# A change to a kernel

A Trainium2 kernel in Tile. Each change is traced through the code before it is run; then its result is given, and at the end why.

## The inputs

From the reference program:

~~~python
D_MODEL = 1024
BATCH = 1
SEQ = 512
DEPTH = 1
HEAD_DIM = 64
MEM_LEN = 256
NORM_EPS = 1e-6
NEG = -1e30
SCALE = HEAD_DIM ** -0.5
A_HEADS = 4
A_CONFIGS = ((128, 1), (512, 4), (2048, 16))
B_HEADS = 4
SB_BLOCK = 128
C_HEADS = 4
C_KV_HEADS = 2
C_WINDOW = 128
D_HEADS = 4
MOBA_BLOCK = 256
MOBA_TOPK = 3
MOBA_QCHUNK = 16
BAND_BLOCK = 128
REL_BUCKETS = 32
REL_MAX_DIST = 2048
A_BIAS_LO = 0
C_BIAS_LO = A_HEADS
D_BIAS_LO = A_HEADS + C_HEADS
REL_HEADS = A_HEADS + C_HEADS + D_HEADS
X_HEADS = 4
X_HEAD_DIM = 64
X_W = X_HEADS * X_HEAD_DIM
X_SCALE = X_HEAD_DIM ** -0.5
D_FF = 4 * D_MODEL
A_W = A_HEADS * HEAD_DIM
B_W = B_HEADS * HEAD_DIM
C_QW = C_HEADS * HEAD_DIM
C_KVW = C_KV_HEADS * HEAD_DIM
D_W = D_HEADS * HEAD_DIM
IN_WIDTH = 3 * A_W + 3 * B_W + C_QW + 2 * C_KVW + 3 * D_W
MIX_WIDTH = A_W + B_W + C_QW + D_W
DEPTH_2 = 2
CTX_LEN = 256
GRID_W = 64
A_WIDTH = 512
A_GROUPS = 4
CHUNK = 128
B_HEADS_2 = 8
B_QK_DIM = 64
B_V_DIM = 2 * B_QK_DIM
Q_BLOCK = 128
CONV_W = 3
def setup_inputs(seed=0):
    out = dict(first_inputs(seed))
    for name, value in second_inputs(seed + 1).items():
        if name != "x":
            out[name + "_2"] = value
    return out
def setup_inputs(seed=0):
    import zlib
    import numpy as np
    out = dict(_drawn_inputs(seed))
    spreads = {}
    factors = {'g_group': 3.155,
     'sinks': 8.0,
     'g_cross': 8.0,
     'g_mem': 8.0,
     'g_mlp': 3.232,
     'norm1_g_2': 4.537,
     'norm2_g_2': 19.636,
     'sgu_ln_g_2': 52.279,
     'sgu_b_2': 52.221,
     'q_norm_g_2': 31.46,
     'k_norm_g_2': 33.232,
     'lam_q1_2': 3.578,
     'lam_k1_2': 200.0,
     'lam_q2_2': 6.678,
     'lam_k2_2': 200.0,
     'subln_g_2': 200.0,
     'ffn_conv_b_2': 19.925}
    for name, (base, spread) in spreads.items():
        noise = np.random.default_rng([zlib.crc32(name.encode()), seed]).standard_normal(out[name].shape)
        drawn = base * np.exp(spread * noise) if base else spread * noise
        out[name] = __import__('jax').numpy.asarray(drawn.astype(out[name].dtype))
    for name, factor in factors.items():
        out[name] = (out[name] * factor).astype(out[name].dtype)
    return out
~~~

## The kernel

This version passes the check below. Parts that the changes do not touch are left out, as marked.

~~~python
import copy
import heapq
import math
from contextlib import ExitStack
import numpy as np
import concourse.bass as bass
import concourse.tile as tile
from concourse import mybir
F32 = mybir.dt.float32
F32R = mybir.dt.float32r
AF = mybir.ActivationFunctionType
ALU = mybir.AluOpType
AX = mybir.AxisListType
PSUM = bass.MemoryType.PSUM
DRAM = bass.MemoryType.DRAM
P = 128
D = 1024
KT = 8
S = 512
CT = 256
EPS = 1e-6
NEG = -1e30
DEPTH_2 = 2
LAM_INIT = [0.8 - 0.6 * math.exp(-0.3 * l) for l in range(DEPTH_2)]
GELU_C = math.sqrt(2.0 / math.pi)
BIG = 2.0 ** 60
NEVER = 1e9
BASE = {'c0': 10.8, 'sq': 3.5, 'sc': 1.62, 'sm': 5.5, 'ln': 6.5, 'sv': 2.5, 'nrm': 3.7, 'pow': 2.5, 'mm': 0.8, 'qk': 8.0, 'tp': 1.0, 'pair': 5.57, 'soft': 7.5, 'at': 1.5, 'av': 8.47, 'sub': 8.78, 'tk': 1.5, 'tkf': 1.3, 'lnj': 0.3, 'tph': 0.3, 'nh': 0.8, 'ms': 2.0, 'nb': 6.0, 'xq': 1.0, 'rb': 1.3, 'tps': 1.5, 'ahead': 90}
TUNE = {0: {'ahead': 62, 'mm': 0.74, 'nh': 1.57, 'rb': 2.18, 'sq': 2.94}, 1: {'ahead': 103, 'sc': 1.75, 'sub': 8.08, 'tk': 1.24, 'tkf': 1.2}, 2: {'ms': 1.66, 'nh': 0.71, 'qk': 3.25, 'rb': 1.44, 'tk': 1.05, 'tkf': 1.29, 'tp': 0.92, 'xq': 0.98}, 3: {'ahead': 71, 'tk': 1.38, 'tkf': 0.91}, 4: {'ahead': 148, 'at': 1.62, 'av': 7.79, 'mm': 0.79, 'sub': 7.87, 'tk': 2.1, 'tkf': 1.68, 'tph': 0.36}, 5: {'ahead': 125, 'ms': 3.1, 'nb': 5.44, 'pow': 1.6, 'sq': 4.51, 'tp': 0.57}}
def flat(ap):
    return ap.rearrange("p a b -> p (a b)")
def T_S(st):
    return st.T / S
class Stream:
    def __init__(self, kern, T, which):
        self.k, self.T, self.nt, self.which, self.wh = kern, T, T // P, which, None
class Kern:
    def __init__(self, tc, I, out, ctx):
        self.tc, self.nc, self.I, self.out, self.ctx = tc, tc.nc, I, out, ctx
        self.uid = self.seq = 0
        self.c_mm = 0.2135 / 512
        self.lat_us = dict(BASE)
        self.chain, self.last_pe, self.spent = False, None, 0.0
        self.pe_log = []
    def nm(self, s):
        self.uid += 1
        return f"{s}_{self.uid}"
    def pool(self, stack, name, space=None, side="left"):
        kw = {"side": side} if space is None else {"space": space}
        if space != DRAM:
            kw["reuse_waits"] = "tile"
        return stack.enter_context(self.tc.tile_pool(name=self.nm(name), bufs=1, **kw))
    def pe(self, ins):
        self.pe_log.append(ins.ins.name)
        if self.chain:
            if self.last_pe is not None:
                self.follow(ins, self.last_pe)
            self.last_pe = ins.ins.name
        return ins
    def load(self, dst, src, ahead=None):
        ins = self.nc.sync.dma_start(dst, src)
        ahead = ahead or self.lat_us["ahead"]
# ... lines 63 to 71 stand in the diff
        return self.pe(self.nc.tensor.matmul(out, lhsT, rhs, **k))
    def tr(self, out, *a, **k):
        self.spent += math.prod(out.shape[1:]) * self.c_mm * 2
        return self.pe(self.nc.tensor.transpose(out, *a, **k))
    def after(self, delay, fn, res=(), need=()):
        flag = []
        self.seq += 1
        heapq.heappush(self.pend, (self.clock + delay, self.seq, fn, res, need, flag))
        return flag
    def run_due(self):
        ran = False
        while self.pend and self.pend[0][0] <= self.clock:
            due, sq, fn, res, need, flag = heapq.heappop(self.pend)
            t = max([r[0] for r, _ in res], default=0.0) if all(need) else NEVER
            if t > self.clock:
                heapq.heappush(self.pend, (t if t < NEVER else self.clock + 0.2, sq, fn, res, need, flag))
                continue
            self.spent = 0.0
            fn()
            self.clock += self.spent
            for r, hold in res:
                r[0] = self.clock + hold
                r.sort()
            flag.append(1)
            ran = True
        return ran
    def run(self, streams, share=None, chain=False, tune=None):
        self.clock, self.pend, self.chain, self.last_pe = 0.0, [], chain, None
        self.lat_us.update(BASE)
        self.lat_us.update(TUNE.get(tune, {}))
        for r in self.res:
            r[:] = [0.0] * len(r)
        n = len(streams)
        done, wait, spent = [False] * n, [None] * n, [0.0] * n
        while not all(done) or self.pend:
            self.run_due()
            live = [k for k in range(n) if not done[k] and (wait[k] is None or wait[k]())]
            if not live:
                assert self.pend or not all(done)
                nxt = [self.pend[0][0]] if self.pend else []
                self.clock = max(self.clock + 0.25, min(nxt)) if nxt and all(done) else self.clock + 0.25
                continue
            k = min(live, key=lambda k: spent[k] / share[k]) if share else live[0]
            wait[k] = None
            self.spent = 0.0
            try:
                wait[k] = next(streams[k])
            except StopIteration:
                done[k] = True
            spent[k] += self.spent
            self.clock += self.spent
        self.chain = False
        return spent + [self.clock]
    def wchunk(self, st, src):
        nc = self.nc
        if len(src.shape) == 3:
            src = src.rearrange("p a b -> p (a b)")
        elif len(src.shape) == 4:
            src = src.rearrange("p a b c -> p (a b c)")
        total, F = src.shape[1], st.wF
        pieces = []
        for o in range(0, total, F):
            n = min(F, total - o)
            raw = st.wpool.tile([P, F], F32, tag=st.wtag + "r", bufs=st.wbufs[0], name=self.nm("wr"))
            self.load(raw[:, :n], src[:, o:o + n])
            hl = st.wh() if st.wh else st.wpool.tile([P, 2, F], F32R, tag=st.wtag + "h", bufs=st.wbufs[1], name=self.nm("wh"))
# ... lines 138 to 145 left out
        mm = self.mm
# ... lines 147 to 153 left out
        mm = self.mm
# ... lines 155 to 162 left out
    def proj_x(self, ps, W, X, i, N):
        mm = self.mm
        sl = slice(i * P, (i + 1) * P)
        n = len(X)
        for j, x in enumerate(X):
            wh, wl = W(j * N, N)
            mm(ps, x[:, 0, sl], wh, start=j == 0, stop=False)
            mm(ps, x[:, 0, sl], wl, start=False, stop=False)
            mm(ps, x[:, 1, sl], wh, start=False, stop=j == n - 1)
# ... lines 172 to 175 left out
    def rstd_b(self, st, xs, width, mid=None):
# ... lines 177 to 187 left out
        yield self.when(st.r_tp)
        ps = st.ps_tp()
        for i in range(nt):
            self.mm(ps[:, 2 * i:2 * i + 2], acc[:, i * P:(i + 1) * P], self.ones[:, :2], start=True, stop=True)
        self.hold(st.r_tp, lt["tp"])
# ... lines 193 to 200 left out
        yield self.when(st.r_tp)
        pb = st.ps_tp()
        for i in range(nt):
            self.mm(pb[:, i * P:(i + 1) * P], rs[:, i:i + 1].to_broadcast([P, P]), self.ident, start=True, stop=True)
        self.hold(st.r_tp, len(xs) * lt["rb"] * T / S + 1)
# ... lines 206 to 228 left out
    def square(self, st, sums, k, x, sl, j, scale=1.0):
# ... lines 230 to 232 left out
        for o in range(sl.start, sl.stop, w):
# ... lines 234 to 239 left out
    def norm_half(self, st, hf, sums, xs, H, gain, shift, r1=None):
        nc, lt = self.nc, self.lat_us
        w, nt = st.T // 2, st.nt // 2
        sl = slice(hf * w, hf * w + w)
        yield self.pause(lt["sq"] - 1.5)
        yield self.when(st.r_tp)
        ps = st.ps_tp()
        for k, (acc, *last) in enumerate(sums):
            for i in range(nt):
                c, o = 2 * (k * nt + i), i * P
                self.mm(ps[:, c:c + 2], acc[:, sl.start + o:sl.start + o + P], self.ones[:, :2], start=True, stop=False)
                self.mm(ps[:, c:c + 2], last[hf][:, o:o + P], self.ones[:, :2], start=False, stop=True)
        self.hold(st.r_tp, lt["tp"])
        two = len(sums) == 2
# ... lines 254 to 263 left out
        yield self.when(st.r_tp)
        pb = st.ps_tp()
# ... lines 266 to 268 left out
        self.hold(st.r_tp, lt["nb"])
        for j, x in enumerate(xs):
            t = st.th()
            nc.vector.scalar_tensor_tensor(t, x[:, sl], gain(j), pb[:, :w], ALU.mult, ALU.mult)
            nc.scalar.activation(H[j][:, 0, sl], t, AF.Identity, bias=shift(j), scale=1.0)
            if j % 2:
                nc.scalar.activation(t, t, AF.Identity, bias=shift(j), scale=1.0)
                nc.gpsimd.tensor_tensor(H[j][:, 1, sl], t, H[j][:, 0, sl].bitcast(F32), op=ALU.subtract)
            else:
                nc.vector.scalar_tensor_tensor(H[j][:, 1, sl], t, shift(j), H[j][:, 0, sl].bitcast(F32),
                                               ALU.add, ALU.subtract)
            if two and j == 3:
                t = st.th()
                nc.scalar.activation(t, pb[:, w:2 * w], AF.Copy)
                nc.scalar.dma_start(r1[:, sl], t)
        yield
    def tail(self, st, X, weights, A, update, norm):
        T, w = st.T, st.T // 2
        for n in range(KT - st.keep):
            ps = st.ps_mm()
# ... lines 289 to 293 left out
        for hf in range(2):
            sl = slice(hf * w, hf * w + w)
            for n, W in zip(range(KT - st.keep, KT), Ws):
                ps = st.ps_mm()[:, :w]
                self.proj_t(ps, W, [a[:, :, sl] for a in A])
                update(n, ps, sl)
                self.square(st, norm["sums"], 0, X[n], sl, n)
# ... lines 301 to 303 left out
        nc, I = self.nc, self.I
# ... lines 305 to 317 left out
    def make_bias(self, st, ap):
        nc, I = self.nc, self.I
# ... lines 320 to 322 left out
        for a, b in ((0, 512), (512, w)):
# ... lines 324 to 327 left out
            ps = st.ps_mm()
# ... lines 329 to 337 left out
    def bias_turn(self, st, ap, r, width):
        t = ap.tile([P, 512], F32, tag="bias", bufs=2, name=self.nm("bias"))
        ps = st.ps_mm()
# ... lines 341 to 343 left out
    def block1_proj(self, st, es):
        nc, I = self.nc, self.I
# ... lines 346 to 351 left out
        with ExitStack() as e2:
            xp = self.pool(e2, "xin")
            sp = st.ps_tp()
# ... lines 355 to 375 left out
        def stat():
# ... lines 377 to 382 left out
            self.after(lt["pow"], spread, [(st.r_tp, lt["tp"] + 1.0)])
        def spread():
            pb = st.ps_tp()
# ... lines 386 to 392 left out
        def proj_pair(ci, scale=1.0):
            t = bp.tile([P, 2, 512], F32, tag="b4", bufs=6, name=self.nm("qk"))
            out = []
            for a in range(2):
                W = early.pop(ci + a, None) or self.wchunk(st, I["w1t"][ci + a])
                ps = st.ps_mm()
# ... lines 399 to 407 left out
        def proj_v(ci):
            t = bp.tile([P, 4, 256], F32, tag="b4", bufs=6, name=self.nm("v"))
            W = self.wchunk(st, I["w1v"][ci])
            for i in range(4):
                ps = st.ps_mm()
# ... lines 413 to 425 left out
        tp = st.ps_tp()
        for i in range(4):
            self.tr(tp[:, i * P:(i + 1) * P], ckv[:, 1, i * P:(i + 1) * P], self.ident)
        nc.scalar.activation(cv, tp.rearrange("p (i c) -> p i c", c=P), AF.Copy)
# ... lines 430 to 438 left out
        R["av"] = yield from proj_v(0)
    def block1_attn(self, st, ap):
        nc, I = self.nc, self.I
# ... lines 442 to 446 left out
        pair = {}
# ... lines 448 to 459 left out
        def opener(pr):
            if "yt" not in pr:
                pr["yt"] = st.ps_av()
            return pr["yt"]
        def finish(pr, m, t):
            y = pr["y"] = ap.tile([P, S], F32, tag="y", bufs=st.yb, name=self.nm("y"))
            nc.scalar.activation(y, pr["yt"], AF.Copy)
            if t == 1:
                group_norm(m, [pair[m, 0]["y"], y])
            else:
                pair[m, 0]["y"] = y
        def group_norm(m, ys):
# ... lines 472 to 480 left out
            def stat():
                ps = st.ps_tp()
# ... lines 483 to 487 left out
                self.after(lt["pow"], spread, [(st.r_tp, lt["tp"] + lt["tps"])])
            def spread():
                pb = st.ps_tp()
# ... lines 491 to 501 left out
            self.after(lt["nrm"], stat, [(st.r_tp, lt["tp"])])
        normed = []
        def softmax_head(m, t, q, k, v, off, T, width, sink=None):
# ... lines 505 to 507 left out
            pr = pair.setdefault((m, t), {})
            for i in range(4):
# ... lines 510 to 512 left out
                yield when(st.r_mm)
                ps = st.ps_mm()
                self.mm(ps[:, :n], qs[qo:qo + 64, i * P:(i + 1) * P], ks[ko:ko + 64, lo:lo + n], start=True, stop=True)
                hold(st.r_mm, self.spent + lt["sc"])
# ... lines 517 to 528 left out
                def turn(i=i, lo=lo, n=n, s=s, pv=vflags[-1], vf=(vf := [])):
                    tp = st.ps_tp()
                    for j in range(n // P):
                        self.tr(tp[:, j * P:(j + 1) * P], s[:, j * P:(j + 1) * P], self.ident)
                    pt = ap.tile([P, 512], F32, tag="pt", bufs=2, name=self.nm("pt"))
                    nc.scalar.activation(pt[:, :n], tp[:, :n], AF.Copy)
                    def values():
                        yt = opener(pr)
# ... lines 537 to 539 left out
                        if off and i == 3:
                            finish(pr, m, t)
                    self.after(lt["at"], lambda: (values(), vf.append(1)), [(st.r_av, 1.0 if off and i == 3 else 0)],
                               [pv] + (norms[-1:] if off and i == 3 and t else []))
                slots.append(self.after(lt["sm"], turn, [(st.r_tp, lt["tp"])], [slots[-1] if slots else [1], vflags[-2]]))
                vflags.append(vf)
                yield
        def stick_head(t, q, k, v, off):
# ... lines 548 to 550 left out
            pr = pair.setdefault((1, t), {})
# ... lines 552 to 556 left out
            for j in range(4):
# ... lines 558 to 560 left out
                yield when(st.r_mm)
                ps = st.ps_mm()
                self.mm(ps[:, :n], ks[ko:ko + 64, j * P:(j + 1) * P], qs[qo:qo + 64, j * P:S], start=True, stop=True)
                hold(st.r_mm, self.spent + lt["sc"])
# ... lines 565 to 570 left out
            for j in range(4):
# ... lines 572 to 575 left out
                self.follow(ln, last.ins.name)
# ... lines 577 to 582 left out
            def cum(j):
                n = S - j * P
                c = st.ps_tp()
# ... lines 586 to 597 left out
            def values():
                yt = opener(pr)
# ... lines 600 to 603 left out
                if off:
                    finish(pr, 1, t)
            n0 = len(zfree)
            for j in range(4):
                slots.append(self.after(lt["ln"] + lt["lnj"] * j, lambda j=j: cum(j), [(st.r_tp, lt["tp"] + 0.4)],
# ... lines 609 to 617 left out
        def branch(m, q, k, v, row0, width, sink):
            r = self.bias_load(ap, row0, width)
            for h in range(4):
                yield when(st.r_mm)
                T = self.bias_turn(st, ap, r, width)
                hold(st.r_mm, self.spent + 0.8)
# ... lines 624 to 632 left out
        yield from branch(0, heads_of(R["aq"]), heads_of(R["ak"]), R["av"], 0, S, False)
# ... lines 634 to 640 left out
    def block1_cross(self, st, ap):
        nc, I, lt = self.nc, self.I, self.lat_us
# ... lines 643 to 652 left out
        for n in range(KT):
# ... lines 654 to 656 left out
            ps = st.ps_mm()
# ... lines 658 to 665 left out
        for a in range(2):
            hl = self.wchunk(st, I["wxq"][a])
            ps = st.ps_mm()
# ... lines 669 to 681 left out
        def turn(i, o, h, yt, s):
            tp = st.ps_tp()
            for j in range(2):
                self.tr(tp[:, j * P:(j + 1) * P], s[:, j * P:(j + 1) * P], self.ident)
            pt = ap.tile([P, CT], F32, tag="pt", bufs=3, name=self.nm("pt"))
            nc.scalar.activation(pt, tp[:, :CT], AF.Copy)
            vflags.append(self.after(lt["at"], lambda: values(i, o, h, yt, pt), (), [vflags[-1]]))
        for hp in range(2):
            yt = st.ps_av()
            for h in (2 * hp, 2 * hp + 1):
                o = 64 * (h % 2)
                for i in range(4):
                    if len(slots) >= 4:
                        yield lambda f=slots[-4]: bool(f)
                    yield self.when(st.r_mm)
                    ps = st.ps_mm()
                    self.mm(ps[:, :CT], q[o:o + 64, hp, i * P:(i + 1) * P], kx[o:o + 64, hp, :], start=True, stop=True)
                    self.hold(st.r_mm, 2.0)
# ... lines 700 to 706 left out
                    slots.append(self.after(lt["sm"], lambda i=i, o=o, h=h, yt=yt, s=s: turn(i, o, h, yt, s),
                                            [(st.r_tp, lt["tp"])], slots[-1:]))
# ... lines 709 to 711 left out
        for a in range(2):
            hl = self.wchunk(st, I["wxo"][a])
            for nn in range(4):
                ps = st.ps_mm()
# ... lines 716 to 720 left out
    def block1_mlp(self, st):
        nc, I = self.nc, self.I
# ... lines 723 to 729 left out
        for G in (7, 7, 6, 6, 6):
# ... lines 731 to 734 left out
            for n in range(lo, lo + G):
                hl = self.wchunk(st, I["w1up"][n])
                ps = st.ps_mm()
# ... lines 738 to 745 left out
            for n in range(KT):
                hl = self.wchunk(st, I["w1down"][n, :, lo:lo + G, :])
                ps = st.ps_mm()
# ... lines 749 to 761 left out
    def mem_kv(self, st):
        nc, I = self.nc, self.I
# ... lines 764 to 772 left out
        for a in range(2):
            hl = self.wchunk(st, I["wxk"][a])
            ps = st.ps_mm()
# ... lines 776 to 779 left out
        for i in range(2):
            ps = st.ps_mm()
# ... lines 782 to 797 left out
        cp, I, L = self.cpool, self.I, self.lay[l]
# ... lines 799 to 803 left out
    def ada(self, st, l, ap, n0=0, n1=24):
        nc, I = self.nc, self.I
# ... lines 806 to 811 left out
        for n in range(n0, n1):
            yield self.when(st.r_mm)
            ps = st.ps_mm()[:, :256]
# ... lines 815 to 821 left out
            row = ap.tile([P, 256], F32, tag="row", bufs=1, name=self.nm("row"))
            nc.scalar.activation(row, ps, AF.Copy)
            self.hold(st.r_mm, 1.0)
            yield
            yield self.pause(1.0)
            yield self.when(st.r_tp)
            pm = st.ps_tp()
            for b in range(2):
                self.mm(pm[:, 2 * b:2 * b + 2], row[:, b * P:(b + 1) * P], self.sel, start=True, stop=True)
            self.hold(st.r_tp, 0.8)
# ... lines 832 to 842 left out
    def layer_params(self, l):
        nc, I = self.nc, self.I
# ... lines 845 to 852 left out
        pr = self.mpool.tile([P, 2, 64], F32, tag="lampr", name=self.nm("lampr"))
        nc.vector.tensor_tensor(pr, lv[:, 0:2, :], lv[:, 2:4, :], ALU.mult)
        nc.vector.tensor_reduce(dd[:, 0:2], pr, AX.X, ALU.add)
# ... lines 856 to 871 left out
        for nme, sc in (("q", 0.125), ("k", 1.0)):
            gt = bc(nme + "g", 64, f"{nme}g{l}")
            if sc != 1.0:
                nc.vector.tensor_scalar(gt, gt, sc, None, op0=ALU.mult)
# ... lines 876 to 883 left out
        nc, I = self.nc, self.I
# ... lines 885 to 919 left out
                nc.vector.tensor_tensor(a5(t2)[:, :, hf, :], a5(src)[:, :, 1 - hf, :], a5(sn)[:, :, hf, :], ALU.mult)
            nc.vector.tensor_tensor(t1, t1, t2, ALU.add)
        nc.vector.tensor_tensor(v4(t1), v4(t1), ss[:, 8:12].unsqueeze(2).to_broadcast([P, 4, 64]), ALU.mult)
        return t1
    def pause(self, us):
        t = self.clock + self.spent + us
        return lambda: self.clock >= t
    def when(self, r):
        return lambda: r[0] <= self.clock
    def hold(self, r, us):
        r[0] = self.clock + self.spent + us
        r.sort()
    def proj_tok(self, st, W, H, i, sinks):
        yield self.when(st.r_mm)
        ps = st.ps_mm()[:, :256]
        self.proj_x(ps, W, H, i, 256)
        w = 256 // len(sinks)
        for k, t in enumerate(sinks):
            self.nc.scalar.activation(t, ps[:, k * w:(k + 1) * w], AF.Copy)
        self.hold(st.r_mm, self.lat_us["mm"])
        yield
    def turn_split(self, st, src, hi, lo):
        nc = self.nc
        n = src.shape[1] // P
        tp = st.ps_tp()
        for j in range(n):
            self.tr(tp[:, j * P:(j + 1) * P], src[:, j * P:(j + 1) * P], self.ident)
        t = tp[:, :n * P].rearrange("p (j t) -> p j t", t=P)
        nc.scalar.activation(hi, t, AF.Copy)
        nc.vector.tensor_tensor(lo, t, hi.bitcast(F32), ALU.subtract)
    def keys_values(self, st, l, H, ap):
        nc, I = self.nc, self.I
        T, nt, lt = st.T, st.nt, self.lat_us
        gains = self.lay[l]["kg"][:, None, :].to_broadcast([P, 4, 64])
        flags = []
        for c in range(4):
            KS = ap.tile([P, 2, 2, T], F32R, tag="KS", bufs=1, name=self.nm("KS"))
            W = self.wchunk(st, I["wk1"][c])
            for i in range(nt):
                if flags:
                    yield lambda f=flags[-1 if i == 0 else max(-2, -len(flags))]: bool(f)
                t = ap.tile([P, 256], F32, tag="ts", bufs=2, name=self.nm("ts"))
                yield from self.proj_tok(st, W, H, i, [t])
                t = self.qk_tok(st, l, t, i, ap, gains)
                def later(t=t, i=i, KS=KS, c=c):
                    sl = slice(i * P, (i + 1) * P)
                    self.turn_split(st, t, KS[:, 0, :, sl], KS[:, 1, :, sl])
                    if i == nt - 1:
                        for hh in range(2):
                            nc.scalar.dma_start(self.kd[l][2 * c + hh], KS[:, :, hh, :].bitcast(F32))
                flags.append(self.after(lt["qk"], later, [(st.r_tp, lt["tp"])]))
            V = ap.tile([P, nt, 256], F32, tag="V", bufs=2, name=self.nm("V"))
            W = self.wchunk(st, I["winv"][l, 10 + c])
            for i in range(nt):
                yield from self.proj_tok(st, W, H, i, [V[:, i, :]])
            for hh in range(2):
                nc.scalar.dma_start(self.vd[l][2 * c + hh], V[:, :, hh * P:(hh + 1) * P])
        yield lambda: bool(flags[-1])
    def attention(self, st, l, H, ap):
        nc, I = self.nc, self.I
        L, lt = self.lay[l], self.lat_us
        T, nt = st.T, st.nt
        lat = st.which == 0
        nk = T + CT if lat else T
        nkt = nk // P
        kd, vd = self.kd[l], self.vd[l]
# ... lines 986 to 992 stand in the diff
            V = {}
            for h in range(8):
                g = G[h]
                if h > 1:
                    yield lambda h=h: bool(G[h - 2]["scored"])
                KQ = g["KQ"] = ap.tile([P, 2, 2, nk], F32R, tag="KQ", bufs=2, name=self.nm("KQ"))
                if lat:
                    nc.gpsimd.dma_start(KQ[:, :, 0, T:], kd[h])
                W = self.wchunk(st, I["winv"][l, 2 + h])
                for i in range(nt):
                    if len(flags) >= st.tpb:
                        yield lambda f=flags[-st.tpb]: bool(f)
                    t = ap.tile([P, 256], F32, tag="ts", bufs=st.tsb, name=self.nm("ts"))
                    yield from self.proj_tok(st, W, H, i, [t])
                    t = self.qk_tok(st, l, t, i, ap, gains)
                    def later(t=t, i=i, KQ=KQ, h=h):
                        sl = slice(i * P, (i + 1) * P)
                        self.turn_split(st, t, KQ[:, 0, :, sl], KQ[:, 1, :, sl])
                        if not lat and i == nt - 1:
                            nc.scalar.dma_start(kd[h], KQ[:, :, 0, :].bitcast(F32))
                    f = self.after(lt["qk"], later, [(st.r_tp, lt["tp"] + lt["tph"])])
                    flags.append(f)
                    g["f"].append(f)
                if h % 2 == 0:
                    if h > 0:
                        yield lambda h=h: bool(G[h - 2]["done"])
                    for k in range(2):
                        V = G[h + k]["V"] = ap.tile([P, nkt, P], F32, tag="V", bufs=3, name=self.nm("V"))
                        if lat:
                            self.load(V[:, nt:, :], vd[h + k])
                    W = self.wchunk(st, I["winv"][l, 10 + h // 2])
                    for i in range(nt):
                        yield from self.proj_tok(st, W, H, i, [G[h]["V"][:, i, :], G[h + 1]["V"][:, i, :]])
                    for k in range(2):
                        G[h + k]["ready"] = True
                        if not lat:
                            nc.scalar.dma_start(vd[h + k], G[h + k]["V"])
        turns, vflags, yflags = [[1]], [[1]], [[1]]
        def attend():
            for h in range(8):
                g = G[h]
                yield lambda g=g: len(g["f"]) == nt and all(g["f"]) and "ready" in g
                t0 = self.clock + lt["tp"]
                yield lambda t0=t0: self.clock >= t0
                for i in range(nt):
                    if len(turns) > st.ppb - 2:
                        yield lambda f=turns[2 - st.ppb]: bool(f)
                    yield (lambda: sum(t <= self.clock for t in st.r_pair) > 1 - lat)
                    turns.append(unit(h, i, g))
                    for _ in range(2 - lat):
                        self.hold(st.r_pair, lt["pair"] * nk / 768)
                    yield
                g["scored"].append(1)
            yield lambda: all(g["end"] for g in G)
        def unit(h, i, g):
            sl = slice(i * P, (i + 1) * P)
            KQ = g["KQ"]
            if i == 0:
                g["dh"] = self.small()
# ... lines 1052 to 1065 stand in the diff
            else:
                for a in range(2):
                    nc.vector.tensor_reduce(sm[:, a:a + 1], sc[a], AX.X, ALU.max, negate=True)
            nc.vector.tensor_tensor(sm[:, 0:1], sm[:, 0:1], L["lnk"], ALU.add)
            p0 = ap.tile([P, nk], F32, tag="pp", bufs=st.ppb, name=self.nm("p0"))
            p1 = ap.tile([P, nk], F32, tag="pp", bufs=st.ppb, name=self.nm("p1"))
            nc.scalar.activation(p0, sc[0], AF.Exp, bias=sm[:, 0:1], scale=1.0, accum_out=dh[:, i:i + 1])
            nc.scalar.activation(p1, sc[1], AF.Exp, bias=sm[:, 1:2], scale=1.0, accum_out=sm[:, 2:3])
            nc.vector.reciprocal(sm[:, 3:4], sm[:, 2:3])
            nc.vector.scalar_tensor_tensor(sm[:, 4:5], dh[:, i:i + 1], L["nlam"], sm[:, 3:4], ALU.mult, ALU.mult)
            nc.vector.scalar_tensor_tensor(p0, p1, sm[:, 4:5], p0, ALU.mult, ALU.add)
            at, turned, vf, pv = [], [], [], vflags[-1]
            def turn(b, w):
                if b == 0:
                    at.append(ap.tile([P, nkt, P], F32, tag="at", bufs=st.atb, name=self.nm("at")))
                tp = st.ps_tp()
                for j in range(w):
                    self.tr(tp[:, j * P:(j + 1) * P], p0[:, (b + j) * P:(b + j + 1) * P], self.ident)
                nc.scalar.activation(at[0][:, b:b + w, :], tp[:, :w * P].rearrange("p (j t) -> p j t", t=P), AF.Copy)
                if b + w < nkt:
                    self.after(0, lambda: turn(b + w, min(4, nkt - b - w)), [(st.r_tp, lt["tp"])])
                else:
                    turned.append(1)
                    self.after(lt["at"], lambda: (values(), vf.append(1)), [(st.r_av, lt["av"] if i == nt - 1 else 0)],
                               [pv, ysl] if i == nt - 1 else [pv])
            def values():
                if i == 0:
                    g["o"] = st.ps_av()
                for j in range(nkt):
                    self.mm(g["o"][:, sl], at[0][:, j, :], g["V"][:, j, :], start=j == 0, stop=j == nkt - 1)
                st.r_at[-1] = self.clock
                st.r_at.sort()
                if i == nt - 1:
                    g["done"].append(1)
                    sub_norm()
            def sub_norm():
                o, sm = g["o"], self.small()
                y = ap.tile([P, T], F32, tag="sl", bufs=1, name=self.nm("ysl"))
                for m in range(nt):
                    ms = slice(m * P, (m + 1) * P)
                    nc.scalar.activation(y[:, ms], o[:, ms], AF.Square, accum_out=sm[:, m:m + 1])
                nc.vector.tensor_tensor(dh[:, 4:4 + nt], dh[:, :nt], dh[:, :nt], ALU.mult)
                nc.vector.tensor_scalar(dh[:, 4:4 + nt], dh[:, 4:4 + nt], EPS, 1e-37, op0=ALU.mult, op1=ALU.max)
                nc.vector.scalar_tensor_tensor(sm[:, 4:4 + nt], sm[:, :nt], 1.0 / P, dh[:, 4:4 + nt], ALU.mult, ALU.add)
                nc.gpsimd.tensor_tensor(sm[:, 8:8 + nt], sm[:, 4:4 + nt], self.mhalf[:, :nt], op=ALU.pow)
                nc.vector.tensor_tensor(dh[:, 8:8 + nt], dh[:, :nt], sm[:, 8:8 + nt], ALU.mult)
                nc.vector.scalar_tensor_tensor(sm[:, 12:12 + nt], dh[:, 8:8 + nt], 2.0 ** -60.5, sm[:, 8:8 + nt],
                                               ALU.is_gt, ALU.mult)
                for m in range(nt):
                    ms = slice(m * P, (m + 1) * P)
                    nc.vector.scalar_tensor_tensor(y[:, ms], o[:, ms], sm[:, 12 + m:13 + m], L["gsub"], ALU.mult, ALU.mult)
                def turn_y():
                    tp = st.ps_tp()
                    for m in range(nt):
                        self.tr(tp[:, m * P:(m + 1) * P], y[:, m * P:(m + 1) * P], self.ident)
                    nc.scalar.activation(y, tp[:, :T], AF.Copy)
                    nc.scalar.dma_start(st.yd[:, h, :], y)
                    g["end"].append(1)
                self.after(lt["sub"], turn_y, [(st.r_tp, lt["tp"])])
            self.after(lt["soft"], lambda: turn(0, min(4, nkt)), [(st.r_tp, lt["tp"]), (st.r_at, NEVER)], [turns[-1]])
            vflags.append(vf)
            ysl = yflags[-1]
            if i == nt - 1:
                yflags.append(g["end"])
            return turned
        return attend(), project()
    def gelu2(self, st, pool, ps, out, n):
# ... lines 1133 to 1139 left out
    def take(self, st, n):
        def f():
            if st.r_mm[0] > self.clock:
                return False
            st.r_mm[0] = self.clock + 24 * n * self.c_mm * self.lat_us["tkf"] + self.lat_us["tk"]
            st.r_mm.sort()
            return True
        return f
    def mixer_a(self, st, l, H, mp, sp):
        nc, I = self.nc, self.I
# ... lines 1150 to 1163 left out
        for g in range(2):
            if g:
                W = self.wchunk(st, I["winv"][l, g])
            for i in range(nt):
                yield self.take(st, 256)
                ps = st.ps_mm()[:, :256]
# ... lines 1170 to 1180 left out
        for g in range(4):
            W = self.wchunk(st, I["wint"][l, g])
            yield self.take(st, T)
            ps = st.ps_mm()[:, :T]
# ... lines 1185 to 1189 left out
            pm = st.ps_mm()[:, :T]
# ... lines 1191 to 1202 left out
    def mixer_c(self, st, l, H, mp):
        nc, I = self.nc, self.I
# ... lines 1205 to 1208 left out
        def proj(n):
            yield self.take(st, T)
            ps = st.ps_mm()[:, :T]
# ... lines 1212 to 1232 left out
    def mixer_gate(self, st, l, H, mp, M, b, Y):
        nc, I = self.nc, self.I
        T = st.T
        first = not M
        for n in range(KT):
            yield self.take(st, T)
            ps = st.ps_mm()[:, :T]
# ... lines 1240 to 1244 left out
            ps = st.ps_mm()[:, :T]
# ... lines 1246 to 1253 left out
    def mixer_sum(self, st, l, H, M):
        nc, I = self.nc, self.I
        L = self.lay[l]
        T, w = st.T, st.which
        with ExitStack() as es:
# ... lines 1259 to 1269 left out
            for n0 in range(0, KT, st.gtb):
                ns = range(n0, min(KT, n0 + st.gtb))
                gs = []
                for n in ns:
                    ps = st.ps_mm()[:, :T]
# ... lines 1275 to 1279 left out
                for n, gt in zip(ns, gs):
                    W = self.wchunk(st, I["wb"][l, n])
                    ps = st.ps_mm()[:, :T]
# ... lines 1283 to 1293 left out
    def mixer_b(self, st, l, H, M):
        nc, I = self.nc, self.I
# ... lines 1296 to 1300 left out
        for n in range(KT):
# ... lines 1302 to 1304 left out
            ps = st.ps_mm()[:, :T]
# ... lines 1306 to 1310 left out
    def dense_tail(self, st, l, Mh):
        nc, I = self.nc, self.I
# ... lines 1313 to 1315 left out
        with ExitStack() as es:
# ... lines 1317 to 1331 left out
            def add(gate):
                def f(n, ps, sl):
                    nc.vector.scalar_tensor_tensor(X[n][:, sl], ps, L[gate][:, n, 0:1], X[n][:, sl], ALU.mult, ALU.add)
# ... lines 1335 to 1340 left out
            held = {ci: st.ps_mm() for ci in first}
            for hf in range(2):
                sl = slice(hf * (T // 2), (hf + 1) * (T // 2))
                for ci, W in zip(first, Ws):
                    self.proj_t(held[ci][:, sl], W, [h[:, :, sl] for h in H])
                    yield
            lo = 0
            for k, G in enumerate((7, 8, 7)):
                hid = []
                for n in range(lo, lo + G):
                    uv = []
                    for b in range(2):
                        ci = n + 22 * b
                        ps = held.pop(ci, None)
                        if ps is None:
                            ps = st.ps_mm()
# ... lines 1357 to 1374 left out
                else:
                    for n in range(KT):
                        ps = st.ps_mm()
# ... lines 1378 to 1387 left out
    def ffn(self, st, l):
        nc, I = self.nc, self.I
# ... lines 1390 to 1395 left out
        with ExitStack() as es:
            fp = self.pool(es, "ffn", side=st.side)
            lo = 0
            for G in (8, 7, 7):
                hid = []
                for n in range(lo, lo + G):
                    uv = []
                    for b in range(2):
                        ci = n + 22 * b
                        ps = st.ps_mm()[:, :T]
# ... lines 1406 to 1417 left out
                for n in range(KT):
                    hl = self.wchunk(st, I["wdown"][l, n, :, lo:lo + G, :])
                    ps = st.ps_mm()[:, :T]
# ... lines 1421 to 1433 left out
def build(tc, I, out, parts=("b1", "ctx", "l0", "l1"), dbg=None):
    nc = tc.nc
    with ExitStack() as ctx:
# ... lines 1437 to 1451 left out
        lat = Stream(K, S, 0)
        cs = Stream(K, CT, 1)
        lat.side, cs.side = "left", "right"
        lat.xd = K.dpool.tile([P, KT, S], F32, tag="xd", name="xd")
        lat.yd = K.dpool.tile([P, KT, S], F32, tag="yd", name="yd")
        cs.yd = K.dpool.tile([P, KT, CT], F32, tag="ydc", name="ydc")
        cs.xd = K.dpool.tile([P, KT, CT], F32, tag="xdc", name="xdc")
        lat.atb, lat.tkb, lat.tsb, lat.tpb, lat.ppb, lat.fub, lat.fhb, lat.gtb, lat.ub, lat.y4b = 1, 4, 3, 3, 4, 8, 10, 8, 3, 4
        cs.atb, cs.tkb, cs.tsb, cs.tpb, cs.ppb, cs.fub, cs.fhb, cs.gtb, cs.ub, cs.y4b = 1, 4, 2, 2, 3, 6, 8, 3, 3, 4
        lat.pb, lat.yb, cs.adb = 4, 3, 2
        lat.t1b, cs.t1b = 4, 3
# ... lines 1463 to 1466 left out
        lat.keep = 4
# ... lines 1468 to 1480 left out
        def psum(es, tag, bufs, w=512):
            pool = K.pool(es, tag, PSUM)
            return lambda: pool.tile([P, w], F32, tag=tag, bufs=bufs, name=K.nm(tag))
        def resources(mm, tp, av, pair):
            lat.r_at, cs.r_at = [0.0] * lat.atb, [0.0] * cs.atb
            K.res = [[0.0] * n for n in (mm, tp, av, pair)] + [lat.r_at, cs.r_at]
            lat.r_mm, lat.r_tp, lat.r_av, lat.r_pair = K.res[:4]
            cs.r_mm, cs.r_tp, cs.r_av, cs.r_pair = lat.r_mm, lat.r_tp, lat.r_av, lat.r_mm
        with ExitStack() as p1:
# ... lines 1490 to 1495 left out
            lat.ps_tp, lat.ps_mm, lat.ps_av = psum(p1, "tp", 2), psum(p1, "mm", 4), psum(p1, "av", 2)
            cs.ps_mm, cs.ps_tp, cs.ps_av, cs.ps_pair = lat.ps_mm, lat.ps_tp, lat.ps_av, lat.ps_mm
            resources(4, 2, 2, 1)
# ... lines 1499 to 1529 left out
                    return t.bitcast(F32R).rearrange("p (a b) -> p a b", a=2)
                cs.wh = wh
                with ExitStack() as es:
                    yield from K.keys_values(cs, 1, cs.H, K.pool(es, "kv", side="right"))
                cs.wh = None
            split = [24, 0]
            def ada_b(ap):
                yield from K.ada(cs, 0, ap, 8, split[0])
                if split[1]:
                    yield from K.ada(cs, 1, ap, 0, split[1])
            def ada_c(ap):
                K.apool = ap
                if split[0] < 24:
                    yield from K.ada(cs, 0, ap, split[0], 24)
                yield from K.ada(cs, 1, ap, split[1])
                K.layer_params(1)
            full = "ctx" in parts
            M = []
            with ExitStack() as pa:
                K.b4pool = K.pool(pa, "b4")
                with ExitStack() as pw:
                    lat_hl(pw)
                    lat_tmp(pw, bufs=5)
                    lat_w(pw, 1024, (3, 3))
                    seg([K.block1_proj(lat, pa), fill_a(K.pool(pw, "ada", side="right"))], True)
                with ExitStack() as pt:
                    ap = K.pool(pt, "at1")
                    for nme in ("strict", "nstrict", "tri", "anti"):
                        t = ap.tile([P, P], F32, tag=nme, name=nme)
                        K.load(t, I[nme])
                        setattr(K, nme, t)
                    streams = [K.block1_attn(lat, ap)]
                    if full:
                        fil = copy.copy(cs)
                        mp = K.pool(pt, "mixc", side="right")
                        fil.wpool, fil.wtag = mp, "fw"
                        streams += K.attention(cs, 0, cs.H, K.pool(pt, "attc", side="right"))
                        ea = ExitStack()
                        streams += [fill_b(fil, mp, ea, M), ada_b(K.pool(ea, "ada", side="right"))]
                    seg(streams, True)
            with ExitStack() as pa:
                lat_hl(ctx)
                lat_x(ctx)
                lat_tmp(pa)
                lat_w(pa, 1024, (2, 3))
                def main_c():
                    with ExitStack() as pt:
                        yield from K.block1_cross(lat, K.pool(pt, "cross"))
                    with ExitStack() as pt:
                        lat.pool = K.pool(pt, "mlp")
                        yield lambda: "G1" in K.lay[0]
                        yield from K.block1_mlp(lat)
                seg([main_c()] + ([fill_c(M), ada_c(K.pool(pa, "ada", side="right"))] if full else []), True)
        if "l0" in parts:
            fil = copy.copy(lat)
            def sgu(mp, sp, out):
                fil.X = lat.X
                out += yield from K.mixer_a(fil, l, lat.H, mp, sp)
            def rest(mp, Y, M):
                yield from K.mixer_gate(fil, l, lat.H, mp, M, 0, Y)
                Y = yield from K.mixer_c(fil, l, lat.H, mp)
                yield from K.mixer_gate(fil, l, lat.H, mp, M, 2, Y)
            def dense(M):
                Mh = yield from K.mixer_sum(lat, l, lat.H, M)
                yield from K.dense_tail(lat, l, Mh)
            for l in range(2):
                if f"l{l}" not in parts:
# ... lines 1597 to 1605 stand in the diff
                    fw = fil.wpool
                    with ExitStack() as pt:
                        sp = K.pool(pt, "sgu", side="right")
                        fil.wpool, fil.wbufs = sp, (3, 5)
                        K.run([sgu(mp, sp, Y)], tune=3)
                    fil.wpool, fil.wbufs = fw, (2, 4)
                    lat_w(pw, 512, (2, 5))
                    seg([*K.attention(lat, l, lat.H, K.pool(pw, "attn")), rest(mp, Y, M)], True)
                with ExitStack() as pw:
                    lat_w(pw, 1024, (2, 7))
                    lat_tmp(pw, True)
                    lat.ps_tp, lat.ps_mm = psum(pw, "tp", 2), psum(pw, "mm", 4)
                    K.run([dense(M)], tune=5)
        if "v" in parts:
            print(done)
        for j in range(KT):
            nc.sync.dma_start(out[:, j, :], lat.X[j])
def _tile_t(w):
    k, n = w.shape
    return w.reshape(k // P, P, n // P, P).transpose(2, 1, 0, 3)
def _tile_x(w, c):
    k, n = w.shape
    return w.reshape(k // P, P, n // c, c).transpose(2, 1, 0, 3)
def _vec(g):
    return np.moveaxis(g.reshape(g.shape[:-1] + (-1, P)), -1, 0)
def prepare(inp):
    a = {k: np.asarray(v) for k, v in inp.items()}
    f = np.float32
    o = {}
    o["xT"] = a["x"][0].T.reshape(KT, P, S).transpose(1, 0, 2)
    o["memT"] = a["mem"][0].T.reshape(KT, P, CT).transpose(1, 0, 2)
    o["ctxT"] = a["ctx_2"][0].T.reshape(KT, P, CT).transpose(1, 0, 2)
    o["gv1"] = _vec(np.stack([a["g_mix"][0], a["g_group"][0], a["g_cross"][0], a["g_mem"][0], a["g_mlp"][0], a["g_final"]]))
    w = a["w_in"][0]
    cq = w[:, 1536:1792].reshape(D, 4, 64)[:, [0, 2, 1, 3]].reshape(D, 256)
    wt = np.concatenate([w[:, 0:512], w[:, 768:1280], w[:, 2048:2560], cq, w[:, 1792:2048]], axis=1)
    o["w1t"] = _tile_t(wt)
    o["w1v"] = _tile_x(np.concatenate([w[:, 512:768], w[:, 1280:1536], w[:, 2560:2816]], axis=1), 256)
    o["w1out"] = _tile_t(a["w_out"][0])
    o["wxq"] = _tile_t(a["w_xq"][0])
    o["wxk"] = _tile_t(a["w_xkv"][0][:, :256])
    o["wxv"] = _tile_x(a["w_xkv"][0][:, 256:], 256)[0]
    o["wxo"] = _tile_t(a["w_xo"][0]).reshape(2, 4, P, 2, P).transpose(0, 2, 1, 3, 4)
    o["w1up"] = _tile_t(a["w_up"][0])
    o["w1down"] = _tile_t(a["w_down"][0])
    o["rel"] = a["rel_table"]
    o["sinks"] = a["sinks"].reshape(1, 4)
    o["cT"] = np.stack([a["c_2"][0], a["c_ctx_2"]]).reshape(2, KT, P).transpose(2, 1, 0)
    o["ada"] = np.stack([_tile_x(a["ada_w_2"][l], 256) for l in range(2)])
    o["adab"] = np.stack([a["ada_b_2"][l].reshape(48, P).T for l in range(2)])
    o["gn"] = np.stack([_vec(np.stack([a["norm1_g_2"][l], a["norm2_g_2"][l]])) for l in range(2)])
    wint, winv = [], []
    for l in range(2):
        w = a["w_in_2"][l]
        q, k = (w[:, o:o + 1024].reshape(D, 2, 8, 64).transpose(0, 2, 1, 3).reshape(D, 8, 128) for o in (1024, 2048))
        kq = np.concatenate([k, q], axis=2).reshape(D, 2048)
        winv.append(_tile_x(np.concatenate([w[:, 512:1024], kq, w[:, 3072:4096]], axis=1), 256))
        wint.append(_tile_t(np.concatenate([w[:, 0:512], w[:, 4096:]], axis=1)))
    o["wk1"] = _tile_x(k.reshape(D, 1024), 256)
    o["wint"], o["winv"] = np.stack(wint), np.stack(winv)
    o["sgulng"] = a["sgu_ln_g_2"].reshape(2, 4, P).transpose(0, 2, 1)
    o["sgub"] = a["sgu_b_2"].reshape(2, 512)
    o["sguwT"] = a["sgu_w_2"].transpose(0, 3, 1, 2)
    o["qg"], o["kg"] = a["q_norm_g_2"], a["k_norm_g_2"]
    o["lamv"] = np.stack([a["lam_q1_2"], a["lam_q2_2"], a["lam_k1_2"], a["lam_k2_2"]], axis=1).reshape(2, 256)
    o["sublng"] = a["subln_g_2"]
# ... lines 1672 to 1709 left out
def kernel(**inputs):
# ... lines 1711 to 1714 left out
    arrays, I = {}, {}
    for name, v in arrs.items():
        arrays[f"in_{name}_dram"] = v
        I[name] = nc.dram_tensor(f"in_{name}_dram", v.shape, F32, kind="ExternalInput").ap()
    out = nc.dram_tensor("out_0_dram", (P, KT, S), F32, kind="ExternalOutput").ap()
# ... lines 1720 to 1724 left out
~~~

## The check

Each version is built for the chip and then run in the instruction-level simulator with its race detector on. The run must end, and the outputs must be finite and agree with the reference within bounds. A version can fail by a data race, a semaphore race, a deadlock, NaN or inf, wrong values, a read of memory that it has not written, or a refusal by the build. The simulator fills memory that was never written with NaN and refuses most reads of bytes that still belong to an earlier tile. Tile gives a tile its slot at its first write; tiles of one tag take their slots in the order in which the code first writes them, while other ready work may be reordered; a deadlock over slots is found when the kernel is built.

## Change 1, to the kernel above

~~~diff
--- before.py
+++ after.py
@@ -63,9 +63,9 @@
         if len(self.pe_log) > ahead:
             self.follow(ins, self.pe_log[-ahead])
         return ins
-    def follow(self, ins, name):
+    def follow(self, ins, name, kind=mybir.DependencyClass.NoSync):
         self.tc.add_manual_dep(
-            ins.ins, name, mybir.DependencyInfo(mybir.DependencyClass.NoSync, mybir.DependencyReason.DATA),
+            ins.ins, name, mybir.DependencyInfo(kind, mybir.DependencyReason.DATA),
             reason="issue order")
     def mm(self, out, lhsT, rhs, **k):
         self.spent += math.prod(out.shape[1:]) * self.c_mm * (1 if rhs.dtype == F32R else 4)
@@ -986,7 +986,11 @@
         if lat:
             self.rope_params(l, ap)
         gains = None if lat else L["kqg"]
-        order = [(k, u, min(512, nk - u), a) for k in range(3) for u in range(0, nk, 512) for a in range(2)]
+        if lat:
+            order = [(0, 0, 256, 1), (0, 0, 512, 0), (1, 0, 256, 1), (2, 0, 256, 1), (1, 0, 512, 0), (0, 256, 512, 1),
+                     (2, 0, 512, 0), (1, 256, 512, 1), (0, 512, 256, 0), (1, 512, 256, 0), (2, 256, 512, 1), (2, 512, 256, 0)]
+        else:
+            order = [(k, 0, nk, a) for k in range(3) for a in range(2)]
         G = [dict(f=[], scored=[], done=[], end=[]) for _ in range(8)]
         def project():
             flags = []
@@ -1052,14 +1056,18 @@
             dh, sm = g["dh"], self.small()
             if lat:
                 pr = st.ps_pair()
-                pr = pr.rearrange("p (a k) -> p a k", a=2)[:, :, :nk]
+                pr = pr.rearrange("p (a k) -> p a k", a=2)
                 sc = [pr[:, 0, :], pr[:, 1, :]]
             else:
                 sc = [st.ps_pair()[:, :nk] for _ in range(2)]
             spent = self.spent
             for k, u, w, a in order:
                 r = slice(64 * a, 64 * a + 64)
-                self.mm(sc[a][:, u:u + w], KQ[r, k // 2, 1, sl], KQ[r, k % 2, 0, u:u + w], start=k == 0, stop=k == 2)
+                m = self.mm(sc[a][:, u:u + w], KQ[r, k // 2, 1, sl], KQ[r, k % 2, 0, u:u + w], start=k == 0, stop=k == 2)
+                if (k, u, w, a) == (2, 0, 256, 1):
+                    shared = m.ins.name
+                if (k, u, w, a) == (0, 512, 256, 0):
+                    self.follow(m, shared, mybir.DependencyClass.Sync)
             self.spent = (spent + self.spent) / 2
             if lat:
                 nc.vector.tensor_reduce(sm[:, 0:2], pr, AX.X, ALU.max, negate=True)
@@ -1597,9 +1605,9 @@
                     continue
                 M, Y = [], []
                 with ExitStack() as pw:
-                    lat.ps_pair, lat.ps_mm = psum(pw, "pair", 1, 2048), psum(pw, "mm", 2)
+                    lat.ps_pair, lat.ps_mm = psum(pw, "pair", 1, 1536), psum(pw, "mm", 3)
                     lat.ps_tp, lat.ps_av = psum(pw, "tp", 1), psum(pw, "av", 1)
-                    resources(2, 1, 1, 1)
+                    resources(3, 1, 1, 1)
                     fil.ps_mm, fil.r_mm = lat.ps_mm, lat.r_mm
                     fil.wpool, fil.wtag, fil.wbufs, fil.wF = K.pool(pw, "fw", side="right"), "fw", (2, 4), 512
                     mp = K.pool(pw, "mixac", side="right")
~~~

### Trace

1. The diff, hunk by hunk.
- Hunk 1: `follow` gains `kind`, default `NoSync`; existing callers are unchanged.
- Hunk 2: `order` becomes an explicit list of twelve `(k, u, w, a)` for `lat`, and `(k, 0, nk, a)` for the context stream.
- Hunk 3: the slice `[:, :, :nk]` on `pr` goes; in `unit`, matmul `(0, 512, 256, 0)` gets a `Sync` edge to matmul `(2, 0, 256, 1)` through the new name `shared`.
- Hunk 4: PSUM tag `pair` shrinks from 2048 to 1536 columns, tag `mm` grows from 2 to 3 slots, `resources(3, 1, 1, 1)`.

2. PSUM space. `pair` is 1536 × 4 B = 6144 B, three banks. `mm` is 3 × 2048 = 6144 B, `tp` 2048 B, `av` 2048 B. The sum is 16384 B, exactly 8 banks of 2 KiB. Before it was 8192 + 4096 + 2048 + 2048 = 16384 B. Every size is a whole number of banks, so `pair` starts on a bank boundary and the build has room.

3. Shapes. For `lat`, `nk = T + CT` = 768. `rearrange("p (a k) -> p a k", a=2)` on 1536 gives k = 768 = nk, so the dropped slice would be the identity. `sc[0]` is flat columns 0..767 and `sc[1]` is 768..1535. Banks of the tile: B0 = 0..511, B1 = 512..1023, B2 = 1024..1535. B1 is now shared: `sc[0][:, 512:768]` fills its lower half and `sc[1][:, 0:256]` its upper half.

4. The twelve matmuls in issue order, with `start=k == 0`, `stop=k == 2`:
- 1 `(0,0,256,1)`: flat 768..1023, B1, start.
- 2 `(0,0,512,0)`: 0..511, B0, start.
- 3 `(1,0,256,1)`: B1 upper, adds.
- 4 `(2,0,256,1)`: B1 upper, adds, stop; this is `shared`.
- 5 `(1,0,512,0)`: B0.
- 6 `(0,256,512,1)`: 768 + 256 = 1024..1535, B2, start.
- 7 `(2,0,512,0)`: B0, stop.
- 8 `(1,256,512,1)`: B2.
- 9 `(0,512,256,0)`: 512..767, B1, start.
- 10 `(1,512,256,0)`: B1 lower.
- 11 `(2,256,512,1)`: B2, stop.
- 12 `(2,512,256,0)`: B1 lower, stop.

Does any output cross a bank? None: each lies within 512 aligned columns. Coverage: a = 0 has keys 0..511 and 512..767, a = 1 has 0..255 and 256..767, each with k = 0, 1, 2 in that order. The rhs `KQ[r, k % 2, 0, u:u + w]` ends at most at 768 = nk. Widths 256 and 512 were both in the old list. All 1536 columns are written before `tensor_reduce(sm[:, 0:2], pr, ...)` reads them.

5. Written-bits in B1. Does the start of matmul 9 spoil the a = 1 group? The Trainium skill, "PSUM — Partial Sum Buffer", states that a first matmul clears the bits, not the data, of the whole bank on the quadrants it writes. The output has 128 partitions (`sl` is 128 queries), so matmul 9 clears all of B1. The upper group is 1, 3, 4, finished before 9, and no later matmul addresses 768..1023, so its sums stay readable. The reverse: matmul 1 clears B1 before the lower group opens at 9; 10 and 12 find the bits that 9 set. Were 9 moved ahead of 3 or 4, those would overwrite; the edge from 9 to 4 forbids it, and 1, 3, 4 write the same bytes, so they keep their order. `shared` is bound at entry 4 before its use at entry 9.

6. Row tiles in B1. `r = slice(64 * a, 64 * a + 64)` puts a = 0 on array rows 0..63 and a = 1 on rows 64..127: two row tiles. The same page warns that two TensorE writes from different row tiles into one bank at once collide, and that software must synchronise them. Queue order alone does not do so. In the old layout each `a` had its own two banks; now B1 is written by both. Pairs to order: {1, 3, 4} of row tile 1 against {9, 10, 12} of row tile 0. The line `self.follow(m, shared, mybir.DependencyClass.Sync)` makes 9 wait for the completion of 4. The Trainium skill, "TensorE: Matmul & The Clock Gate", states that matmuls start and end in program order. So 4 complete implies 1 and 3 complete, and 10 and 12, which accumulate on the bytes of 9, start after 9. All nine cross pairs are ordered through that one edge. B0 sees only a = 0 and B2 only a = 1.

7. Across units. `pair` has one slot. Matmul 12 of unit i (row tile 0, B1) precedes matmul 1 of unit i + 1 (row tile 1, B1). Is that pair separated? Unit i + 1 takes a new tile from `st.ps_pair()`, and its first write waits for the release of the old tile, which depends on all accessors, including `tensor_reduce` over `pr` and both `AF.Exp` activations, which themselves wait for matmul 12. This holds for (h, i) = (0, 0) to (0, 1), for (3, 3) to (4, 0), and up to (7, 3), the last unit. The pool is built with `reuse_waits="tile"`.

8. Readers. `activation(p0, sc[0], ...)` reads B0 and half of B1; `activation(p1, sc[1], ...)` reads half of B1 and B2. Both are on ScalarE, so there is no two-engine pair. Both take `bias` from `sm`, written from the VectorE reduce, so they follow that read of all three banks. The reduce depends on every matmul.

9. Deadlock from the new edge? It points from entry 9 back to entry 4, earlier in trace order. With `seg(..., True)` setting the chain, `pe` also links each matmul to its predecessor by `NoSync`, in the same direction, so no cycle forms. The body of `seg` is left out. The wait is for a matmul already issued, which needs only `KQ` and the `pair` slot.

10. Context stream. `nk = T` = 256. The old list had `range(0, 256, 512)` = {0} with width 256, giving `(k, 0, 256, a)`; the new list is identical. It contains `(2, 0, 256, 1)`, so `shared` is set and unused; `(0, 512, 256, 0)` never appears. `sc` there is two separate tiles.

11. The third `mm` slot. `resources(3, 1, 1, 1)` makes `r_mm` three long, matching `bufs` 3, and `fil.ps_mm, fil.r_mm` are rebound on the next line. The emission order shifts, since `when(st.r_mm)` and `take` pass sooner. Could an `mm` tile then wait on a reader traced later? In `proj_tok` the matmuls and the evacuating `activation` are emitted with no `yield` between, so each tile is freed by instructions already traced. The middle lines of `mixer_a`, `mixer_c` and `mixer_gate` are left out. The flags guarding `ts`, `KQ`, `V`, `pp` and `at` are untouched and depend on completion flags, not on the slot count.

12. Weighing. Space is exact, every output fits one bank, and the two groups in B1 run one after the other. The riskiest new access is matmul 9, a start from row tile 0 into the bank that row tile 1 has just written; `self.follow(m, shared, mybir.DependencyClass.Sync)` closes both the collision and the clearing of bits. A residual risk is a race report on B1 for pairs ordered only by way of that edge, then a slot deadlock from the changed emission order. The version is expected to pass.

Verdict before the run: it passes the check (chance of passing: 80 in 100).

### Result

The version failed with a data race.

~~~text
PsumBankConflict: PSUM bank conflict (core 0): PE WRITE(pair_3060_16108) and the earlier PE WRITE(pair_3060_16108) both use PSUM bank 1, partitions 0-31, and nothing orders them: the earlier instruction is PE instruction #8588 and engine PE is only synchronized with PE instructions through #8560. PSUM collision: two Tensor Engine matmuls from different row tiles (stationary operands at SBUF partitions 64 and 0, tiling mode 64x128) write the same PSUM bank quadrant (partitions 0-127 and 0-127) without ordering. The PE array runs different row tiles of one tiling mode concurrently; on trn2 this is NRT error 1004 (PSUM_COLLISION) at 4 or more fp32 columns per matmul and silently wrong sums at 1-2 columns.
Prior Instruction I-16112 :  PE Matmult out=[dt.float32@pair_3060_16108_set+768:[[1536, 128], [1, 256]]] in=[dt.float32r@KQ_2991_15694_set+196608:[[3072, 64], [1, 256]], dt.float32r@KQ_2991_15694_set+198912:[[3072, 64], [1, 128]]] start_tensor_calc=False stop_tensor_calc=True tile_size=(64, 128) tile_position=(64, 0) 
Current Instruction I-16117 :  PE Matmult out=[dt.float32@pair_3060_16108_set+512:[[1536, 128], [1, 256]]] in=[dt.float32r@KQ_2991_15694_set+512:[[3072, 64], [1, 256]], dt.float32r@KQ_2991_15694_set+768:[[3072, 64], [1, 128]]] start_tensor_calc=True stop_tensor_calc=False tile_size=(64, 128) tile_position=(0, 0) 
~~~

## Trying a fix

The message names two PE writes to bank 1 of `pair_3060_16108`. The prior one, I-16112, writes +768, 256 columns, stop set, row tile 64: entry 4, `(2, 0, 256, 1)`. The current one, I-16117, writes +512, start set, row tile 0: entry 9, `(0, 512, 256, 0)`. They are the two ends of the added `Sync` edge, yet entry 4 is PE #8588 and PE is synchronized only through #8560. So an edge between two TensorE instructions gave queue order and no completion wait. The new `order` and the 1536-column tile make both row tiles share that bank. A repair must supply a completion wait through another engine. A VectorE read of entry 4's output, which entry 9 awaits, keeps three banks. No other printed tile mixes row tiles this way under the change.

~~~diff
--- before.py
+++ after.py
@@ -1065,6 +1065,6 @@
                 r = slice(64 * a, 64 * a + 64)
                 m = self.mm(sc[a][:, u:u + w], KQ[r, k // 2, 1, sl], KQ[r, k % 2, 0, u:u + w], start=k == 0, stop=k == 2)
-                if (k, u, w, a) == (2, 0, 256, 1):
-                    shared = m.ins.name
+                if lat and (k, u, w, a) == (2, 0, 256, 1):
+                    shared = nc.vector.tensor_copy(sm[:, 5:6], sc[1][:, 0:1]).ins.name
                 if (k, u, w, a) == (0, 512, 256, 0):
                     self.follow(m, shared, mybir.DependencyClass.Sync)
~~~

The copy waits for entry 4, and entry 9 waits for the copy by the `Sync` edge and by bank tracking, so entries 1, 3 and 4 are complete before 9, 10 and 12. Entries 5 to 8 use the other banks. Column 5 of `sm` is otherwise unused, no PSUM is added, and no new edge points to later code. Remaining risks are an earlier slot wait for `sm` and a fault from three `mm` slots hidden so far. A pass is likely. Chance of passing: 82 in 100.

The patched version passed the check.

The run confirms that reading entry 4's output on VectorE orders bank 1; it was not run on a chip. That a repair "must" go through another engine was too strict: giving each row tile banks of its own, as before the change, also removes the fault. The patch cures the fault: the copy completes after entry 4, and entry 9 starts after the copy. Whether the kept `Sync` edge or bank tracking supplies that second wait was not tested apart. Three banks and three `mm` slots stay; the cost is one copy per `lat` unit, whose value goes unused.

## Why change 1 failed

The rule is in the Trainium skill, "PSUM — Partial Sum Buffer": different row tiles must not write one bank quadrant unsynchronised. Tile adds nothing beyond queue order directly between two TensorE accesses to a bank of one tile. Before the change 2048 columns put `sc[1]` at 1024..1791, in banks that a = 0 never writes. On a chip an overlap gives error 1004; whether these two overlap, with four 512-column matmuls between them, is not run.

The trace in hindsight. Step 6 found the right bank and the right pair, then closed it with "makes 9 wait for the completion of 4". It assumed that a manual `Sync` edge between two matmuls becomes a semaphore wait on TensorE, and no printed line shows one. Before the change `follow` carried only `NoSync` with `reason="issue order"`, and both branches of `unit` kept the row tiles apart by banks (2048 columns, or one `st.ps_pair()` tile per `a`). With queue order only between two TensorE instructions, "All nine cross pairs are ordered" is false: the message finds the pair of 4 and 9 unordered. In the patched version the order goes through VectorE.

Step 9's "The wait is for a matmul already issued" is false: no such wait existed. Step 12's claim that the `follow` line "closes both the collision and the clearing of bits" is false for the collision. Its "the two groups in B1 run one after the other" holds for the issue order only. The residual risk that it named, a race report on B1 for pairs ordered "only by way of that edge", is the one that came. The counts of steps 2 to 4 hold.

To carry over. When matmuls of two row tiles write one bank quadrant, as after shrinking a PSUM tile, do not count a manual `Sync` edge between two TensorE instructions as a completion wait unless something shows that the wait is emitted; check instead that each row tile keeps banks of its own, or that the later writer waits for another engine that has waited for the earlier one.
